# A change to a kernel

A Trainium2 kernel in raw Bass. Each change is traced through the code before it is run; then its result is given, and at the end why.

## The inputs

From the reference program:

~~~python
D_MODEL = 1024
BATCH = 1
SEQ = 256
DEPTH = 4
CHUNK = 64
N_MIXERS = 3
N_LAYERS_A = (DEPTH + 2) // 3
N_LAYERS_B = (DEPTH + 1) // 3
N_LAYERS_C = DEPTH // 3
RMS_EPS = 1e-6
N_MOD = 6
D_FF = -(-8 * D_MODEL // (3 * 256)) * 256
M_D_INNER = 2 * D_MODEL
M_HEAD_DIM = 64
M_HEADS = M_D_INNER // M_HEAD_DIM
M_GROUPS = 8
M_D_STATE = 128
M_D_CONV = 4
M_CONV_DIM = M_D_INNER + 2 * M_GROUPS * M_D_STATE
M_D_IN_PROJ = M_D_INNER + M_CONV_DIM + M_HEADS
R_HEAD_DIM = 64
R_HEADS = D_MODEL // R_HEAD_DIM
R_DECAY_LORA = max(32, int(round(1.8 * D_MODEL ** 0.5 / 32)) * 32)
R_AAA_LORA = max(32, int(round(1.8 * D_MODEL ** 0.5 / 32)) * 32)
R_GATE_LORA = max(32, int(round(0.6 * D_MODEL ** 0.8 / 32)) * 32)
R_GN_EPS = 64e-5
F_HEAD_DIM = 64
F_HEADS = D_MODEL // F_HEAD_DIM
Q_BLOCK = 128
kernel_name = 'hybrid_ssd_rwkv7_fox_adaln_trunk'
~~~

The reference program's inputs, by name, type and shape:

~~~text
x: float32 [1, 256, 1024]
c: float32 [1, 1024]
ada_w: float32 [4, 1024, 6144]
ada_b: float32 [4, 6144]
norm1_w: float32 [4, 1024]
norm2_w: float32 [4, 1024]
ffn_w1: float32 [4, 1024, 2816]
ffn_w3: float32 [4, 1024, 2816]
ffn_w2: float32 [4, 2816, 1024]
m_in_w: float32 [2, 1024, 6176]
m_conv_w: float32 [2, 4, 4096]
m_conv_b: float32 [2, 4096]
m_dt_bias: float32 [2, 32]
m_A_log: float32 [2, 32]
m_D: float32 [2, 32]
m_norm_w: float32 [2, 2048]
m_out_w: float32 [2, 2048, 1024]
r_mix: float32 [1, 6, 1024]
r_w_rkv: float32 [1, 3, 1024, 1024]
r_w0: float32 [1, 1024]
r_w1: float32 [1, 1024, 64]
r_w2: float32 [1, 64, 1024]
r_a0: float32 [1, 1024]
r_a1: float32 [1, 1024, 64]
r_a2: float32 [1, 64, 1024]
r_g1: float32 [1, 1024, 160]
r_g2: float32 [1, 160, 1024]
r_k_k: float32 [1, 1024]
r_k_a: float32 [1, 1024]
r_r_k: float32 [1, 16, 64]
r_lnx_w: float32 [1, 1024]
r_lnx_b: float32 [1, 1024]
r_out_w: float32 [1, 1024, 1024]
f_qkvf_w: float32 [1, 1024, 3088]
f_fgate_b: float32 [1, 16]
f_q_norm_w: float32 [1, 64]
f_k_norm_w: float32 [1, 64]
f_out_w: float32 [1, 1024, 1024]
~~~

## The kernel

This version passes the check below. Parts that the changes do not touch are left out, as marked.

~~~python
from contextlib import ExitStack
import math
import numpy as np
import concourse.bass as bass
from concourse import mybir
ALU = mybir.AluOpType
ACT = mybir.ActivationFunctionType
AX = mybir.AxisListType
F32 = mybir.dt.float32
F32R = mybir.dt.float32r
P = 128
D = 1024
S = 256
DEPTH = 4
KD = D // P
TT = S // P
# ... lines 17 to 24 left out
HD = 64
R_H = 16
LORA = 64
LORA_G = 160
CH = 64
# ... lines 30 to 69 left out
def trunk(nc, t, out):
    with ExitStack() as ctx:
        def sb(name, shape):
            return ctx.enter_context(nc.sbuf_tensor(name, shape, F32))
        def sem(name):
            return ctx.enter_context(nc.semaphore(name))
        base = -(-nc.sbuf_base // 32) * 32
        ARENA = 25600
        arena = sb("arena", [P, ARENA])
# ... lines 79 to 84 left out
        gate = sb("gate", [P, 2, KD])
# ... lines 86 to 93 left out
        after = sb("after", [P, P])
# ... lines 95 to 100 left out
        before_c = sb("before_c", [P, CH])
# ... lines 102 to 131 left out
        def carve(off, *dims):
            n = int(np.prod(dims))
            assert off + n <= ARENA, (off, n)
            v = arena[:, off:off + n]
            if len(dims) == 2:
                v = v.rearrange("p (a b) -> p a b", a=dims[0])
            elif len(dims) == 3:
                v = v.rearrange("p (a b c) -> p a b c", a=dims[0], b=dims[1])
            elif len(dims) == 4:
                v = v.rearrange("p (a b c d) -> p a b c d", a=dims[0], b=dims[1], c=dims[2])
            return v
        vrow = carve(8192, NVT, P)
        nsq = carve(0, KD, S)
# ... lines 145 to 171 left out
        r_dx, r_xsA, r_xsB, r_s, r_a, r_r, r_k, r_v = A8
        def unsplit(name, off, *shape):
            return nc.alloc_sbuf_tensor_at(name, [P, *shape], F32, offset=w_base + 4 * off)
        NE = 2 * R_H
        r_before, r_P = (unsplit(nm, 2048 * i, NE, CH) for i, nm in enumerate(("r_before", "r_P")))
        r_upto = carve(2048, NE, CH)
        r_KU = unsplit("r_KU", 4096, NE, 2, CH)
        r_Z = carve(16384, NE, CH)
        r_N, r_Arb, r_X = (carve(18432 + 2048 * i, NE, CH) for i in range(3))
        r_GH = arena[:, 18432:24576].rearrange("p (a e d) -> p e a d", a=3, e=NE)[:, :, 0:3:2, :]
        r_F2 = carve(8192, KD, HD)
        r_key_query = arena[:, 6144:14336].rearrange("p (a x) -> p a x", a=2)
        r_T = {c: carve(24576 + 512 * (c - 1), KD, HD) for c in (1, 2)}
        r_St = {c: carve(6144 + 512 * (c - 1), KD, HD) for c in (1, 2, 3)}
        r_F1 = carve(7680, KD, HD)
        r_hid = carve(18432, 3, S)
        r_vt = hT[:, :, :].rearrange("p a b -> p (a b)").rearrange("p (t d) -> p t d", t=TT)
        r_bt = arena[:, 0:2048].rearrange("p (t d) -> p t d", t=TT)
# ... lines 190 to 196 stand in the diff
        dve_full, dve_free = sem("dve_bank_full"), sem("dve_bank_free")
        aux_full, aux_free = sem("aux_bank_full"), sem("aux_bank_free")
        woven_full, woven_read = sem("woven_gates_full"), sem("woven_gates_read")
        acc_full, acc_free = sem("acc_full"), sem("acc_free")
        act_step, dve_step, pool_step = sem("act_step"), sem("dve_step"), sem("pool_step")
        landed = [sem(f"slot_landed{i}") for i in range(RING)]
        ada_used, unit_used = sem("ada_slot_used"), sem("unit_used")
        hi_ready, split_ready = sem("unit_hi_ready"), sem("unit_split_ready")
        h_hi_ready, h_split, g_hi_ready, g_split = sem("h_hi_ready"), sem("h_split"), sem("g_hi_ready"), sem("g_split")
        ident_ready = sem("identity_ready")
        wn_split = sem("narrow_weight_split")
        vcol_ready = sem("vectors_ready")
        consts, vec_landed, x_landed, row_landed = sem("consts"), sem("vectors_landed"), sem("x_landed"), sem("rows_landed")
        first_tap = sem("conv_first_tap")
        masks_ready, nbias_landed = sem("masks_ready"), sem("narrow_bias_landed")
        selectors_ready, pieces_ready = sem("selectors_ready"), sem("sum_pieces_ready")
# ... lines 213 to 218 stand in the diff
        dt_e, decay_ready = sem("dt_e"), sem("decay_rates_ready")
        xbc_silu, a_ready, gmat_ready = sem("xbc_silu"), sem("log_decay_ready"), sem("gmat_ready")
        z_ready, yz_ready, sq_ready, rs_ready, yn_ready = (sem("z_ready"), sem("yz_ready"), sem("sq_ready"),
                                                          sem("rs_ready"), sem("yn_ready"))
        yn_done = sem("yn_done")
        f_sq, f_rs, f_qk = sem("fox_sq"), sem("fox_rs"), sem("fox_qk_ready")
        f_max, f_exp, f_norm = sem("fox_max"), sem("fox_exp"), sem("fox_norm")
        xs_ready, xk_ready, k_scaled = sem("rwkv_xs_ready"), sem("rwkv_key_input_ready"), sem("rwkv_key_scaled")
        r_v2a, r_a2v = sem("rwkv_dve_to_act"), sem("rwkv_act_to_dve")
        r_v2p, r_a2p, inverse_ready = sem("rwkv_dve_to_pe"), sem("rwkv_act_to_pe"), sem("rwkv_first_inverse_ready")
        out_landed = sem("out_landed")
        r_gated = sem("rwkv_result_gated")
        ry_hi_ready, ry_split = sem("rwkv_y_hi_ready"), sem("rwkv_y_split")
        block = ctx.enter_context(nc.Block())
        loads, key_of = [], {}
        def add(key, *parts):
            key_of[key] = len(loads)
            loads.append(parts)
        def slot(n):
            return ring[:, n % RING, :]
        def rows(w, n0, nn):
            return w[:, n0:n0 + nn].rearrange("(k p) n -> p k n", p=P)
# ... lines 241 to 270 left out
        for l in range(DEPTH):
# ... lines 272 to 281 left out
                    if l == 0 and 3 <= i < 7:
                        load_ada(0, 13 + i)
# ... lines 284 to 294 stand in the diff
                    (slice(1024, 2048), t["r_g2"][0, 128:160], (0, 32), 0))
                for i in range(4):
# ... lines 297 to 315 left out
        rout0 = first_unit("rout", 0)
# ... lines 317 to 324 left out
        mark = {}
        def arrive(eng, key):
            n = key_of[key]
            eng.wait_ge(landed[n % RING], arrive_at[n])
            return n
        @block.tensor
        def _(pe):
            jobs = {"act": 0, "dve": 0, "aux": 0}
            def open_bank(who):
                n = jobs[who]
                if n >= 2:
                    pe.wait_ge(act_free if who == "act" else dve_free, n - 1)
                return (psum_act if who == "act" else psum_dve)[n % 2]
            def close_bank(who, last):
                jobs[who] += 1
                last.then_inc(act_full if who == "act" else dve_full, 1)
                return jobs[who]
            def open_two(who):
                n = jobs[who]
                if who == "aux":
                    if n >= 3:
                        pe.wait_ge(aux_free, n - 2)
                    return psum_acc[n % 4], psum_acc[(n + 1) % 4]
                if n:
                    pe.wait_ge(act_free if who == "act" else dve_free, n)
                banks = psum_act if who == "act" else psum_dve
                return banks[n % 2], banks[(n + 1) % 2]
            def close_two(who, first, second):
                jobs[who] += 2
                full = {"act": act_full, "dve": dve_full, "aux": aux_full}[who]
                first.then_inc(full, 1)
                second.then_inc(full, 1)
                return jobs[who]
# ... lines 358 to 368 left out
            def read_out(who, n):
                pe.wait_ge(act_free if who == "act" else dve_free, n)
            def all_read_out():
                if jobs["act"]:
                    pe.wait_ge(act_free, jobs["act"])
                if jobs["dve"]:
                    pe.wait_ge(dve_free, jobs["dve"])
            def mm(o, l, r, start=True, stop=True):
                return nc.tensor.matmul(o, l, r, start=start, stop=stop, skip_group_check=True)
# ... lines 378 to 383 left out
            def keep_busy(n):
                for _ in range(n):
                    mm(psum_acc[0][:, 0:S], ident[:, :], upto[:, 0:S])
            def freed(key, who):
                release[key_of[key]] = ({"act": act_full, "dve": dve_full}[who], jobs[who])
# ... lines 389 to 392 left out
            count = {"which": 0, "unit": 0, "unit_used": 0, "down": 0}
# ... lines 394 to 404 left out
            def down(key, nk, rhs, between, ready=None):
                d = count["down"]
                count["down"] += 1
                if d:
                    pe.wait_ge(acc_free, 4 * d)
# ... lines 410 to 426 left out
                for f in range(KD):
                    o, fs = place(f)
                    for k, stop in zip(range(2), (False, True)):
# ... lines 430 to 440 stand in the diff
                    pe.wait_ge(h_split, need)
                    count["h waited"] = need
                return h_hi2[count["which"]][:, k, r], h_lo[:, k, r]
            def two_tiles(who):
                b = open_bank(who)
# ... lines 446 to 457 left out
            def first_tiles(who, narrow=False, more=None):
                bn = None
                if narrow and who == "act":
                    if jobs["act"]:
                        pe.wait_ge(act_free, jobs["act"])
# ... lines 463 to 548 left out
            def sum_rows(pieces, turn):
                pe.wait_ge(pieces_ready, turn)
                b = open_bank("dve")
                for tt in range(TT):
                    last = tr(b[0:96, tt * P:(tt + 1) * P], pieces[:, tt, :].bitcast(F32))
                return close_bank("dve", last)
            norms = [0]
            def norm(l, which):
                bank = []
# ... lines 558 to 568 stand in the diff
                    close_bank("act", last)
                    if l and which == 0:
                        reduce_part(l, 2)
                    if count["down"]:
                        keep_busy(5 if which else 8 if l == 1 else 2)
                    norms[0] += 1
                    count["which"] = which
# ... lines 576 to 580 left out
            def x_out(j):
                pe.wait_ge(acc_free, 8 * DEPTH - 4 + j + 1)
# ... lines 583 to 601 left out
            def mamba(o):
# ... lines 603 to 609 left out
                if count["down"]:
                    pe.wait_ge(acc_free, 4 * count["down"])
# ... lines 612 to 690 left out
            def fox():
# ... lines 692 to 733 left out
                pe.wait_ge(acc_free, 4 * count["down"])
# ... lines 735 to 778 left out
            def rwkv():
# ... lines 780 to 794 left out
                w2 = slot(n)[:, 1024:2048]
# ... lines 796 to 804 left out
                close_bank("act", last)
                pe.wait_ge(xs_ready, 3)
                g1 = slot(arrive(pe, ("g1",)))[:, 0:1280].rearrange("p (k c) -> p k c", k=KD)
                b = open_bank("act")
                for k in range(KD):
                    mm(b[:, 0:S], g1[:, k, 0:P], r_xsG[:, k, :], k == 0, k == KD - 1)
                for k in range(KD):
# ... lines 812 to 826 stand in the diff
                        bk = open_bank("dve")
                    for k in range(KD):
                        last = mm(bk[:, u * S:(u + 1) * S], w[:, k, u * P:(u + 1) * P], r_xsB[:, k, :], k == 0, k == KD - 1)
# ... lines 830 to 835 stand in the diff
                two_tiles_raw(("rkv", 0, 0), "act", r_xsR)
                note("ksum")
                for j in range(4):
                    pe.wait_ge(r_a2p, j + 1)
                    b = open_bank("dve")
                    close_bank("dve", mm(b[:, :], halves[:, :], arena[:, 4096 + NB * j:4096 + NB * (j + 1)]))
# ... lines 842 to 844 left out
                def values(i):
                    two_tiles_raw(("rkv", 2, i), "act", hT)
                def turned(src):
                    for j in range(4):
                        b = open_bank("act")
                        for tt in range(TT):
                            for u in range(2):
                                last = tr(b[:, (2 * tt + u) * P:(2 * tt + u + 1) * P], src[:, 2 * j + u, tt * P:(tt + 1) * P])
                        close_bank("act", last)
                def bonus(j):
                    close_aux(mm(open_aux()[:, :], halves[:, :], arena[:, 8192 + NB * j:8192 + NB * (j + 1)]))
                KKd, Bi, Ki, Rd = r_s, r_xsA, r_k, r_r
                def half(i):
                    return slice(64 * i, 64 * i + 64)
                def tokens(c):
                    return slice(c * CH, (c + 1) * CH)
                def gram(who, pair, lh, rh):
                    b, last = open_two(who), [None, None]
                    for e in range(8):
                        k, tt = 4 * pair + e // 2, e % 2
                        for q in range(2):
                            for par in range(2):
                                c = tokens(2 * tt + par)
                                last[q] = mm(b[q][half(par), e * CH:(e + 1) * CH], lh[half(q), k, c], rh[half(q), k, c])
                    return close_two(who, *last)
                def each(who, pair, lh, rh):
                    b, last = open_two(who), [None, None]
                    for turn in range(2):
                        for e in range(8):
                            for s in range(2):
                                pr = half(turn ^ s)
                                E = 8 * (2 * pair + s) + e
                                last[s] = mm(b[s][pr, e * CH:(e + 1) * CH], lh[pr, E, :], rh(pr, E))
                    return close_two(who, *last)
                def both(pair, lh):
                    n = jobs["aux"]
                    pe.wait_ge(aux_free, n)
                    for e in range(8):
                        k, tt = 4 * pair + e // 2, e % 2
                        for q in range(2):
                            b = psum_acc[(n + 2 * (e // 4) + q) % 4]
                            for par in range(2):
                                c = tokens(2 * tt + par)
                                o = b[half(par), e % 4 * P:(e % 4 + 1) * P].rearrange("p (a d) -> p a d", a=2)
                                last = mm(o, lh[half(q), k, c], r_key_query[half(q), :, k * S + c.start:k * S + c.stop])
                            if e % 4 == 3:
                                close_aux(last)
                def value(pr, E):
                    h = 2 * (4 * (E // 16) + E % 8 // 2) + E // 8 % 2
                    return r_vt[pr, E % 2, h * HD:(h + 1) * HD]
                pe.wait_ge(acc_free, 4 * count["down"])
                grown, N_read, P_read, X_read = {}, {}, {}, {}
                def product(lv, pair):
                    if lv == 1:
                        read_out("act", N_read[pair])
                        pe.wait_ge(inverse_ready, 2 * pair + 2)
                    else:
                        pe.wait_ge(aux_free, grown[pair])
                    b, last = open_two("dve"), [None, None]
                    for i in range(8):
                        for odd in range(2):
                            E = 16 * pair + 2 * i + odd
# ... lines 907 to 909 left out
                    for s in range(2):
                        b = open_bank("act")
                        for m in range(4):
                            E = 8 * (2 * pair + s) + 2 * m
                            last = tr(b[:, m * P:(m + 1) * P], r_Z[:, E:E + 2, :].rearrange("p e d -> p (e d)"))
                        X_read[pair] = close_bank("act", last)
                def grow(lv, pair):
                    read_out("dve", P_read[pair])
                    read_out("act", X_read[pair])
                    b, last = open_two("aux"), [None, None]
                    for i in range(8):
                        for h in range(2):
                            for odd in range(2):
# ... lines 923 to 957 stand in the diff
                note("chunks")
                for pair in range(2):
                    pe.wait_ge(aux_free, grown[pair])
                    for hf, who in enumerate(("act", "dve")):
                        b, last = open_two(who), [None, None]
                        for turn in range(2):
                            for e in range(4):
                                for s in range(2):
                                    pr = half(turn ^ s)
                                    E = 8 * (2 * pair + s) + 4 * hf + e
# ... lines 968 to 973 stand in the diff
                    for k in range(KD):
                        for n, (lh, rh) in enumerate(terms):
                            for s, c in enumerate(chunks):
                                tt, pr = c // 2, half(c % 2)
                                for q in range(2):
                                    h = 2 * k + q
                                    last[s] = mm(banks[s][half(q), k * HD:(k + 1) * HD], lh(pr, h, tt), rh(pr, h, tt),
# ... lines 981 to 986 left out
                G, H = by_entry(r_GH[:, :, 0, :]), by_entry(r_GH[:, :, 1, :])
# ... lines 988 to 990 left out
                turned = close_two("dve", *chunk_round(open_two("dve"), (2, 1), (G, by_head(r_bt))))
# ... lines 992 to 1008 left out
                close_bank("dve", chunk_round((b,), (3,), (G, by_entry(r_Arb)))[0])
                shifted = jobs["dve"]
                def outer(banks, chunks):
                    last = [None, None]
                    for turn in range(2):
                        for k in range(KD):
                            for s, c in enumerate(chunks):
# ... lines 1016 to 1050 stand in the diff
            b = open_bank("act")
            close_bank("act", tr(b[:, 0:KD], vrow[0:KD, 0, :], KD))
            pe.wait_ge(masks_ready, 1)
            keep_busy(26)
# ... lines 1055 to 1083 left out
        def _(dve):
# ... lines 1085 to 1087 left out
            def tell(ins, s=dve_step, hold=True):
                counts[s.name] = counts.get(s.name, 0) + 1
                ins.then_inc(s, 1)
                if hold:
                    dve.wait_ge(s, counts[s.name])
            def take():
                dve.wait_ge(dve_full, job[0] + 1)
                return psum_dve[job[0] % 2]
            def give(ins):
                job[0] += 1
                ins.then_inc(dve_free, 1)
                dve.wait_ge(dve_free, job[0])
# ... lines 1100 to 1107 left out
            def flat(v):
                return v.rearrange("p a b -> p (a b)")
            def col(name, i, n=1):
                return vcol[:, COL[name] + i:COL[name] + i + n]
            def wide(name, i, n=KD):
                return col(name, i, n).unsqueeze(2).broadcast_to([P, n, S])
# ... lines 1114 to 1201 left out
            norms = [0]
            split_norms = [0]
            def norm(l, which):
                n = KD * norms[0]
                norms[0] += 1
                dve.wait_ge(rstd_ready, norms[0])
# ... lines 1208 to 1220 left out
                dve.wait_ge(wdt_landed, 16 * i)
                tell(V.tensor_copy(wn_hi[:, :, 0:width], wnar[:, :, 0:width]))
                tell(V.tensor_tensor(wn_lo[:, :, 0:width], wnar[:, :, 0:width], wn_hi[:, :, 0:width].bitcast(F32), ALU.subtract), wn_split)
# ... lines 1224 to 1237 stand in the diff
                def low(i):
                    v = slice(2 * i, 2 * i + 2)
                    dve.wait_ge(g_hi_ready, KF // 2 * l + i + 1)
                    tell(V.tensor_tensor(flat(g_lo[:, v, :]), gx[:, i % 3, :], flat(g_hi[:, v, :]).bitcast(F32), ALU.subtract), g_split, hold=False)
                stream(f0 + UNITS)
                for i in range(KF // 2):
                    stream(f0 + 4 * i + 2 + UNITS)
                    b = take()
                    dve.wait_ge(act_free, mark[("ffn", l)][0] + i + 1)
# ... lines 1247 to 1257 left out
            def mamba(o):
# ... lines 1259 to 1306 left out
                for h in range(M_H):
                    if h >= 4 and h % 2 == 0:
                        pair_out((h - 4) // 2)
                    dve.wait_ge(act_free, a0 + h + 1)
# ... lines 1311 to 1315 left out
                def gated(g):
# ... lines 1317 to 1319 left out
                    else:
                        dve.wait_ge(act_free, mark[("zdone", o, g)][0])
# ... lines 1322 to 1395 left out
            def rwkv():
# ... lines 1397 to 1429 left out
                for k in range(KD):
                    if k % 2 == 0:
                        dve.wait_ge(act_free, m0 + 4 + k)
# ... lines 1433 to 1448 left out
                def query(j, s=dve_step):
                    dve.wait_ge(act_free, mark["rproj"][0] + (j + 1 if j < 3 else 6))
# ... lines 1451 to 1457 left out
                def bonus(j):
                    b = take_aux()
                    v = flat(r_v[:, 2 * j:2 * j + 2, :])
                    give_aux(V.tensor_tensor(v, v, b[:, :], ALU.mult))
# ... lines 1462 to 1467 left out
                def both(pair, near, near_mask, far):
                    for i in range(2):
                        for q in range(2):
                            b = take_aux()[:, :].rearrange("p (e a d) -> p e a d", e=4, a=2)
                            E = slice(8 * (2 * pair + q) + 4 * i, 8 * (2 * pair + q) + 4 * i + 4)
                            tell(V.tensor_tensor(near[:, E, :], b[:, :, 0, :], every(near_mask, 4), ALU.mult))
                            give_aux(V.tensor_tensor(far[:, E, :], b[:, :, 1, :], every(upto_c[:, :], 4), ALU.mult))
                def first_inverses(pair):
                    both(pair, r_Z, level[:, 0, :], r_Arb)
                    for u in (2 * pair, 2 * pair + 1):
                        tell(V.tensor_tensor(unit(r_Z, u), unit(r_Z, u), every(eye_c[:, :]), ALU.add), inverse_ready)
                def product(lv, pair):
                    for h in range(2):
                        b = take()
                        give(V.tensor_tensor(unit(r_P, 2 * pair + h), blocks(b), every(level[:, lv, :]), ALU.mult))
                def grow(pair):
                    for odd in range(2):
# ... lines 1485 to 1521 stand in the diff
                for c in (2, 1):
                    b = take()
                    give(V.tensor_tensor(r_T[c][:, :, :], blocks(b), every(eye_c[:, :]), ALU.add))
                b = take_aux()
                give_aux(V.tensor_tensor(r_F2[:, :, :], blocks(b), ending(2), ALU.mult))
# ... lines 1527 to 1533 left out
                for c, rest in ((1, r_F1), (2, r_F2)):
                    stream(rout0 + c)
                    b = take_aux()
                    tell(V.tensor_tensor(r_St[c + 1][:, :, :], blocks(b), ending(c), ALU.mult))
# ... lines 1538 to 1543 stand in the diff
                    dve.wait_ge(act_free, mark["chunks"][0] + 4 + c + 1)
                    give(V.tensor_tensor(r_k[:, :, cs], r_k[:, :, cs], blocks(b), ALU.add))
                for j in range(4):
# ... lines 1547 to 1568 stand in the diff
            for rounded, exact in ((ident_r, ident[:, :]), (neg_r, neg[:, 0:P]), (sel_r, sel[:, :])):
                tell(V.tensor_copy(rounded[:, :], exact), selectors_ready)
# ... lines 1571 to 1599 left out
        def _(act):
# ... lines 1601 to 1603 left out
            def tell(ins, s=act_step, hold=True):
                counts[s.name] = counts.get(s.name, 0) + 1
                ins.then_inc(s, 1)
                if hold:
                    act.wait_ge(s, counts[s.name])
            def take():
                act.wait_ge(act_full, job[0] + 1)
                return psum_act[job[0] % 2]
            def give(ins):
                job[0] += 1
                ins.then_inc(act_free, 1)
                act.wait_ge(act_free, job[0])
            def flat(v):
                return v.rearrange("p a b -> p (a b)")
            def col(name, i):
                return vcol[:, COL[name] + i:COL[name] + i + 1]
# ... lines 1620 to 1638 left out
            norms = [0]
            def log_exp_table():
                nc.scalar.preload_act_table_set("natural_log_exp_and_others")
            def norm(l, which):
                for j in range(3):
                    if norms[0]:
                        act.wait_ge(acc_free, 4 * norms[0] - 3 + j)
                    tell(A(flat(nsq[:, 2 * j:2 * j + 2, :]), flat(x[:, 2 * j:2 * j + 2, :]), ACT.Square), nsq_ready, hold=False)
                if norms[0]:
                    act.wait_ge(seventh_ready, norms[0])
                tell(A(nsq[:, 6, :], x[:, 6, :], ACT.Square), nsq_ready, hold=False)
                if norms[0]:
                    act.wait_ge(acc_free, 4 * norms[0])
# ... lines 1652 to 1658 left out
                for k in range(KD):
                    act.wait_ge(t_ready, KD * norms[0] + k + 1)
# ... lines 1661 to 1666 left out
            def ffn(l):
                f0 = first_unit("up", l, 0, 0)
                def high(i):
                    act.wait_ge(dve_free, mark[("ffn", l)][1] + i + 1)
# ... lines 1671 to 1790 left out
            def fox():
# ... lines 1792 to 1800 left out
                def inv_rms(i):
                    act.wait_ge(dve_free, mark["fox"][1] + i + 1 + (i >= 5))
# ... lines 1803 to 1819 left out
                for p in range(R_H // 2 + 2):
# ... lines 1821 to 1827 left out
                    if p >= 2:
                        for h in (2 * p - 4, 2 * p - 3):
                            b = take()
                            if p >= 4:
                                act.wait_ge(dve_full, d0 + p - 3)
# ... lines 1833 to 1838 stand in the diff
                give(A(r_hid[64:128, 0, :], b[64:128, 0:S], ACT.Copy))
                b = take()
                tell(A(r_hgS[:, 0, :], b[:, 0:S], ACT.Sigmoid))
                give(A(r_hgS[0:32, 1, :], b[0:32, S:2 * S], ACT.Sigmoid))
                for j in range(4):
                    for dst, w in ((r_s, "r_w0"), (r_a, "r_a0")):
# ... lines 1845 to 1849 left out
                def features(dst, j):
                    b = take()
                    give(A(flat(dst[:, 2 * j:2 * j + 2, :]), b[:, :], ACT.Copy))
                def tokens(dst):
                    for j in range(4):
                        b = take()
                        give(A(dst[:, :, 256 * j:256 * j + 256], b[:, :].rearrange("p (t d) -> p t d", t=TT), ACT.Copy))
# ... lines 1857 to 1859 left out
                for j in range(4):
                    act.wait_ge(k_scaled, j + 1)
                    if j == 0:
                        act.wait_ge(dve_free, mark["kproj"][1] + 4)
# ... lines 1864 to 1866 left out
                for j in range(4):
                    act.wait_ge(dve_free, mark["ksum"][1] + j + 1)
# ... lines 1869 to 1871 left out
                tell(A(flat(r_dx), flat(r_dx), ACT.Exp, scale=-E_HALF), r_a2v)
                features(r_raw, 1)
                features(r_raw, 2)
                def blocks(b):
                    return b[:, :].rearrange("p (e d) -> p e d", e=8)
                def powers(pair):
# ... lines 1878 to 1885 stand in the diff
                    for u in (2 * pair, 2 * pair + 1):
                        b = take()
                        give(A(r_KU[:, 8 * u:8 * u + 8, 1, :], blocks(b), ACT.Copy))
                def key_tokens():
                    for j in range(4):
                        b = take()
                        for q in range(2):
                            E = 16 * (j // 2) + 8 * q + 4 * (j % 2)
# ... lines 1894 to 1919 stand in the diff
                for c in range(NC):
                    b = take()
                    give(A(r_k[:, :, c * CH:(c + 1) * CH], blocks(b), ACT.Copy))
# ... lines 1923 to 1938 stand in the diff
                    give(A(v, b[:, :], ACT.Ln, scale=1.0 / HD, bias=epsc[:, 1:2]))
                    tell(A(v, v, ACT.Exp, scale=-0.5), r_a2v)
                for j in range(4):
                    act.wait_ge(r_gated, j + 1)
                    v = slice(2 * j, 2 * j + 2)
                    tell(A(flat(ry_hi[:, v, :]), flat(r_k[:, v, :]), ACT.Copy), ry_hi_ready)
# ... lines 1945 to 1991 left out
        def _(pool):
            G = nc.gpsimd
# ... lines 1994 to 2022 left out
            wide = carve(12288, 8, P)
# ... lines 2024 to 2042 left out
            for l in range(1, DEPTH):
                pool.wait_ge(acc_free, 8 * l - 4)
# ... lines 2045 to 2086 left out
~~~

## The check

Each version is built for the chip and then run in the instruction-level simulator with its race detector on. The run must end, and the outputs must be finite and agree with the reference within bounds. A version can fail by a data race, a semaphore race, a deadlock, NaN or inf, wrong values, a read of memory that it has not written, or a refusal by the build. The simulator fills memory that was never written with NaN and refuses most reads of bytes that still belong to an earlier tile. The race detector takes semaphore waits and drains, with what follows from them, as order. Queue order serves between TensorE's matmuls and transposes, except in the row-tile case below; on another engine it does not order a compute instruction's write after an earlier compute instruction's read, whatever the distance. It also counts as data races, when nothing orders them, two engines on one PSUM bank and 32-partition quadrant, reads included; two matmuls from different row tiles of one tiling mode into one bank and quadrant; and two Pool instructions in which different Q7 cores both read or both write the same 16 partitions, the cores being counted from each operand's start partition. A wait on an engine's compute instruction covers its earlier compute instructions. Most reads of SBUF or PSUM bytes last written under another tensor's name are refused, padding included.

## Change 1, to the kernel above

~~~diff
--- before.py
+++ after.py
@@ -190,7 +190,7 @@
         r_kt = arena[:, 4096:6144].rearrange("p (t d) -> p t d", t=TT)
         r_xsR, r_xsG = r_v, carve(21504, KD, S)
         r_raw, r_E = unsplit("r_raw", 4096, KD, S), unsplit("r_E", 6144, KD, S)
-        r_gate = carve(16384, KD, S)
+        r_gate = r_xsA
         r_hgS = sb("r_hgS", [P, 2, S])
         part_rows = sb("part_rows", [P, S])
         act_full, act_free = sem("act_bank_full"), sem("act_bank_free")
@@ -213,6 +213,7 @@
         c_landed, qkw_landed, d_landed, dskip_ready = sem("c_landed"), sem("qk_norm_landed"), sem("d_skip_landed"), sem("d_skip_ready")
         cond_ready, seventh_ready = sem("cond_ready"), sem("seventh_tile_updated")
         mod_ready = [sem(f"mod_ready{i}") for i in range(2)]
+        pair_added = sem("square_pair_added")
         nsq_ready, rstd_ready, t_ready, h_ready = sem("norm_squares_ready"), sem("rstd_ready"), sem("scaled_ready"), sem("h_ready")
         rows_act, rows_dve = sem("rows_from_act"), sem("rows_from_dve")
         wdt_landed = sem("narrow_weight_landed")
@@ -284,11 +285,11 @@
             elif l % 3 == 1:
                 for i in range(2):
                     load_cols(add, ("rkv", 1, i), t["r_w_rkv"][0, 1], i * 256)
+                add(("g1",), (slice(0, 1280), rows(t["r_g1"][0], 0, LORA_G), P, LORA_G))
                 add(("lora",), (slice(0, 512), rows(t["r_w1"][0], 0, LORA), P, LORA),
                     (slice(512, 1024), rows(t["r_a1"][0], 0, LORA), P, LORA),
                     (slice(1024, 2048), t["r_w2"][0], (0, 64), 0),
                     (slice(1024, 2048), t["r_a2"][0], (64, 128), 0))
-                add(("g1",), (slice(0, 1280), rows(t["r_g1"][0], 0, LORA_G), P, LORA_G))
                 for j, i in [(1, 2), (1, 3)] + [(j, i) for j in (0, 2) for i in range(4)]:
                     load_cols(add, ("rkv", j, i), t["r_w_rkv"][0, j], i * 256)
                 add(("g2",), (slice(0, 1024), t["r_g2"][0, 0:128], (0, 128), 0),
@@ -430,11 +431,8 @@
                         last = mm3(o, (w[k][0][:, fs], w[k][1][:, fs]), rhs(ends[k]), False, stop)
                     if f % 2:
                         last.then_inc(acc_full, 1)
-                    if f == 5:
-                        between(0)
-                        between(1)
-                between(2)
-                between(3)
+                for j in range(4):
+                    between(j)
             def h_parts(k, r=slice(0, S)):
                 need = KD * (count.get("split norms", 0) - 1) + k + 1
                 if need > count.get("h waited", 0):
@@ -558,11 +556,12 @@
                 def pair(j):
                     if not bank:
                         bank.append(open_bank("act"))
-                    if j == 3 and count["down"]:
-                        pe.wait_ge(acc_free, 4 * count["down"] - 3)
-                        keep_busy(1)
-                    for k in (2 * j, 2 * j + 1):
-                        pe.wait_ge(nsq_ready, 5 * norms[0] + (j + 1 if j < 3 else k - 2))
+                    added = count["down"] and j < 2
+                    if added:
+                        pe.wait_ge(pair_added, 2 * (count["down"] - 1) + j + 1)
+                    for k in (2 * j,) if added else (2 * j, 2 * j + 1):
+                        if not added:
+                            pe.wait_ge(nsq_ready, 5 * norms[0] + (j + 1 if j < 3 else k - 2))
                         last = mm(bank[0][:, 0:S], ones[:, :], nsq[:, k, :], k == 0, k == KD - 1)
                     if j < 3:
                         return
@@ -812,15 +811,7 @@
                     last = mm(b[0:32, S:2 * S], g1[:, k, P:LORA_G], r_xsG[:, k, :], k == 0, k == KD - 1)
                 close_bank("act", last)
                 freed(("g1",), "act")
-                read_out("act", mark["rwkv"][0] + 2)
                 for j in range(4):
-                    b, last = open_two("act"), [None, None]
-                    for u in range(2):
-                        c = (2 * j + u) * P
-                        for m in range(2):
-                            pr = slice(64 * m, 64 * m + 64)
-                            last[m] = mm(b[m][:, u * S:(u + 1) * S], w2[pr, c:c + P], r_hid[pr, 0, :])
-                    close_two("act", *last)
                     key, u = ("rkv", 1, 2 + j // 2), j % 2
                     if u == 0:
                         w = slot(arrive(pe, key)).rearrange("p (k c) -> p k c", k=KD)
@@ -830,6 +821,14 @@
                     if u:
                         close_bank("dve", last)
                         freed(key, "dve")
+                    read_out("act", mark["rwkv"][0] + 2)
+                    b, last = open_two("act"), [None, None]
+                    for u in range(2):
+                        c = (2 * j + u) * P
+                        for m in range(2):
+                            pr = slice(64 * m, 64 * m + 64)
+                            last[m] = mm(b[m][:, u * S:(u + 1) * S], w2[pr, c:c + P], r_hid[pr, 0, :])
+                    close_two("act", *last)
                 freed(("lora",), "act")
                 pe.wait_ge(xs_ready, 4)
                 note("rproj")
@@ -923,35 +922,52 @@
                                 last[odd] = mm(b[odd][half(h), i * CH:(i + 1) * CH], r_X[half(odd), 16 * pair + 2 * i + h, :],
                                                r_P[half(odd), 16 * pair + 8 * h + i, :])
                     grown[pair] = close_two("aux", *last)
-                def ahead_of_growth(lv):
-                    if lv in (2, 3):
+                def gate_pair(j):
+                    n = arrive(pe, ("g2",))
+                    b = open_bank("act")
+                    cc = [slice((2 * j + u) * P, (2 * j + u + 1) * P) for u in range(2)]
+                    for u in range(2):
+                        mm(b[:, u * S:(u + 1) * S], slot(n)[:, 0:1024][:, cc[u]], r_hgS[:, 0, :], u == 0, False)
+                    for u in range(2):
+                        last = mm(b[:, u * S:(u + 1) * S], slot(n)[0:32, 1024:2048][:, cc[u]], r_hgS[0:32, 1, :], False, True)
+                    mark["gate", j] = close_bank("act", last)
+                def between_pairs(lv):
+                    if lv in (3, 4):
                         pe.wait_ge(r_v2p, 4)
-                        both(lv - 2, Ki)
-                    if lv < 5:
-                        values(lv - 1)
-                        return
-                    bonus(0)
-                    bonus(1)
-                    each("act", 0, r_before, value)
-                    each("act", 1, r_before, value)
+                        both(lv - 3, Ki)
+                    if lv < 4:
+                        values(lv)
+                    elif lv == 4:
+                        gate_pair(2)
+                    else:
+                        turned(r_s)
+                        bonus(0)
+                        bonus(1)
                 def behind_growth(lv):
-                    if lv in (2, 3, 4):
-                        turned((r_k, r_s, r_v)[lv - 2])
-                    elif lv == 5:
+                    if lv == 1:
+                        turned(r_xsA)
+                    elif lv < 4:
+                        gate_pair(lv - 2)
+                    elif lv == 4:
+                        turned(r_v)
+                    else:
+                        turned(r_k)
+                        each("act", 0, r_before, value)
+                        each("act", 1, r_before, value)
                         bonus(2)
                         bonus(3)
                 pe.wait_ge(r_v2p, 2)
                 both(0, Bi)
                 N_read[0] = gram("act", 0, KKd, Bi)
                 two_tiles_raw(("rkv", 0, 3), "act", r_xsR)
+                values(0)
+                N_read[1] = gram("act", 1, KKd, Bi)
                 pe.wait_ge(r_v2p, 3)
                 both(1, Bi)
-                N_read[1] = gram("act", 1, KKd, Bi)
-                turned(r_xsA)
                 for lv in range(1, 6):
                     product(lv, 0)
+                    between_pairs(lv)
                     product(lv, 1)
-                    ahead_of_growth(lv)
                     grow(lv, 0)
                     grow(lv, 1)
                     behind_growth(lv)
@@ -968,6 +984,8 @@
                                     last[s] = mm(b[s][pr, e * P:(e + 1) * P], r_Z[pr, E, :], r_KU[pr, E, :, :].rearrange("p a d -> p (a d)"))
                         close_two(who, *last)
                 mark["solved"] = jobs["dve"]
+                gate_pair(3)
+                freed(("g2",), "act")
                 all_read_out()
                 def chunk_round(banks, chunks, *terms):
                     last = [None, None]
@@ -1016,35 +1034,23 @@
                                 qr = half(turn ^ s)
                                 last[s] = mm(banks[s][qr, k * HD:(k + 1) * HD], r_St[c][qr, k, :], Rd[qr, k, tokens(c)])
                     return last
-                n = arrive(pe, ("g2",))
-                def gate_pair(j):
-                    b = open_bank("act")
-                    cc = [slice((2 * j + u) * P, (2 * j + u + 1) * P) for u in range(2)]
-                    for u in range(2):
-                        mm(b[:, u * S:(u + 1) * S], slot(n)[:, 0:1024][:, cc[u]], r_hgS[:, 0, :], True, False)
-                        last = mm(b[:, u * S:(u + 1) * S], slot(n)[0:32, 1024:2048][:, cc[u]], r_hgS[0:32, 1, :], False, True)
-                    mark["gate", j] = close_bank("act", last)
                 read_out("dve", shifted - 1)
                 close_two("dve", *outer(open_two("dve"), (1, 2)))
-                gate_pair(0)
                 pe.wait_ge(aux_free, third)
                 read_out("dve", shifted)
                 b = open_bank("dve")
                 close_bank("dve", outer((b,), (3,))[0])
-                gate_pair(1)
                 pe.wait_ge(aux_free, jobs["aux"])
                 note("gn")
                 read_out("dve", jobs["dve"])
                 for j in range(4):
                     b = open_bank("dve")
                     close_bank("dve", mm(b[:, :], halves[:, :], arena[:, 12288 + NB * j:12288 + NB * (j + 1)]))
-                    if j % 2:
-                        gate_pair(2 + j // 2)
-                freed(("g2",), "act")
                 for j in range(4):
                     pe.wait_ge(r_a2p, 4 + j + 1)
                     b = open_bank("act")
                     close_bank("act", mm(b[:, :], halves[:, :], arena[:, NB * j:NB * (j + 1)]))
+                keep_busy(7)
                 down(("rout",), KD, lambda k: (ry_hi[:, k, :], ry_lo[:, k, :]), norm(1, 1), lambda k: pe.wait_ge(ry_split, k // 2 + 1))
             pe.wait_ge(ident_ready, 1)
             pe.wait_ge(c_landed, 16)
@@ -1224,14 +1230,17 @@
             res = [0]
             def residual(g, units):
                 for j in range(4):
-                    if j == 1:
-                        stream(units)
                     dve.wait_ge(acc_full, 4 * res[0] + j + 1)
                     for u in range(2):
                         k = 2 * j + u
                         tell(V.scalar_tensor_tensor(out=x[:, k, :], in0=psum_acc[j][:, u * S:(u + 1) * S], scalar=gate[:, g, k:k + 1],
                                                     in1=x[:, k, :], op0=ALU.mult, op1=ALU.add),
                              acc_free if u else seventh_ready if j == 3 else dve_step, hold=False)
+                    if j in (1, 2) and res[0] + 1 < 2 * DEPTH:
+                        k = 2 * j - 2
+                        dve.wait_ge(nsq_ready, 5 * norms[0] + j)
+                        tell(V.tensor_tensor(nsq[:, k, :], nsq[:, k, :], nsq[:, k + 1, :], ALU.add), pair_added, hold=False)
+                stream(units)
                 res[0] += 1
             def ffn(l):
                 f0 = first_unit("up", l, 0, 0)
@@ -1485,37 +1494,39 @@
                         b = take_aux()
                         v = r_Z[:, 16 * pair + odd:16 * pair + 16:2, :]
                         give_aux(V.tensor_tensor(v, v, blocks(b), ALU.add))
-                def ahead_of_growth(lv):
-                    if lv == 1:
+                def between_pairs(lv):
+                    if lv == 2:
                         tell(V.tensor_tensor(flat(r_a), flat(r_raw), flat(r_k), ALU.mult))
-                        tell(V.tensor_tensor(r_a[:, :, :], r_a[:, :, :], wide("r_r_k", 0), ALU.mult))
-                    elif lv in (2, 3):
-                        both(lv - 2, r_before, before_c[:, :], r_upto)
+                        tell(V.tensor_tensor(flat(r_k), flat(r_k), flat(r_E), ALU.mult))
+                        tell(V.tensor_tensor(r_a[:, :, :], r_a[:, :, :], wide("r_r_k", 0), ALU.mult), r_v2p)
+                    elif lv in (3, 4):
+                        both(lv - 3, r_before, before_c[:, :], r_upto)
                     elif lv == 5:
                         bonus(0)
                         bonus(1)
-                def behind_growth(lv):
-                    if lv == 1:
-                        tell(V.tensor_tensor(flat(r_k), flat(r_k), flat(r_E), ALU.mult), r_v2p)
-                    elif lv == 5:
-                        bonus(2)
-                        bonus(3)
+                def gated_bonus(j):
+                    dve.wait_ge(act_free, mark["gate", j])
+                    for k in (2 * j, 2 * j + 1):
+                        tell(V.scalar_tensor_tensor(out=r_v[:, k, :], in0=r_v[:, k, :], scalar=col("r_lnx_b", k), in1=r_gate[:, k, :],
+                                                    op0=ALU.add, op1=ALU.mult))
                 first_inverses(0)
                 query(3, r_v2p)
                 first_inverses(1)
                 for lv in range(1, 6):
                     product(lv, 0)
+                    between_pairs(lv)
                     product(lv, 1)
-                    ahead_of_growth(lv)
                     grow(0)
                     grow(1)
-                    behind_growth(lv)
+                bonus(2)
+                bonus(3)
                 def ending(c):
                     return pend[:, :, c:c + 1].broadcast_to([P, KD, HD])
                 for pair in range(2):
                     for u in (2 * pair, 2 * pair + 1):
                         b = take()
                         give(V.tensor_copy(r_GH[:, 8 * u + 4:8 * u + 8, :, :], b[:, :].rearrange("p (e a d) -> p e a d", e=4, a=2)))
+                gated_bonus(0)
                 for c, dst in ((0, r_St[1]), (1, r_F1)):
                     b = take_aux()
                     give_aux(V.tensor_tensor(dst[:, :, :], blocks(b), ending(c), ALU.mult))
@@ -1538,6 +1549,8 @@
                     give_aux(V.tensor_tensor(r_St[c + 1][:, :, :], r_St[c + 1][:, :, :], rest[:, :, :], ALU.add))
                 shifted(3)
                 stream(rout0 + 3)
+                for j in range(1, 4):
+                    gated_bonus(j)
                 for c in range(1, NC):
                     b = take()
                     cs = slice(c * CH, (c + 1) * CH)
@@ -1547,22 +1560,19 @@
                     b = take()
                     v = flat(r_k[:, 2 * j:2 * j + 2, :])
                     give(V.scalar_tensor_tensor(out=v, in0=b[:, :], scalar=-1.0 / HD, in1=v, op0=ALU.mult, op1=ALU.add))
-                    if j < 2:
-                        stream(rout0 + 4 + j)
+                    for k in (2 * j, 2 * j + 1):
+                        tell(V.scalar_tensor_tensor(out=r_gate[:, k, :], in0=r_k[:, k, :], scalar=col("r_lnx_w", k), in1=r_gate[:, k, :],
+                                                    op0=ALU.mult, op1=ALU.mult))
+                stream(rout0 + 5)
                 def low(j):
                     v = slice(2 * j, 2 * j + 2)
                     dve.wait_ge(ry_hi_ready, j + 1)
                     tell(V.tensor_tensor(flat(ry_lo[:, v, :]), flat(r_k[:, v, :]), flat(ry_hi[:, v, :]).bitcast(F32), ALU.subtract), ry_split, hold=False)
                 for j in range(4):
                     dve.wait_ge(r_a2v, 8 + j)
-                    v = flat(r_k[:, 2 * j:2 * j + 2, :])
-                    tell(V.tensor_tensor(v, v, flat(r_dx[:, 2 * j:2 * j + 2, :]), ALU.mult))
-                    for u in range(2):
-                        k = 2 * j + u
-                        tell(V.tensor_scalar(r_k[:, k, :], r_k[:, k, :], col("r_lnx_w", k), col("r_lnx_b", k), ALU.mult, ALU.add))
-                    tell(V.tensor_tensor(v, v, flat(r_v[:, 2 * j:2 * j + 2, :]), ALU.add))
-                    dve.wait_ge(act_free, mark["gate", j])
-                    tell(V.tensor_tensor(v, v, flat(r_gate[:, 2 * j:2 * j + 2, :]), ALU.mult), r_gated)
+                    v = slice(2 * j, 2 * j + 2)
+                    tell(V.tensor_tensor(flat(r_k[:, v, :]), flat(r_gate[:, v, :]), flat(r_dx[:, v, :]), ALU.mult))
+                    tell(V.tensor_tensor(flat(r_k[:, v, :]), flat(r_k[:, v, :]), flat(r_v[:, v, :]), ALU.add), r_gated)
                     low(j)
                 stream(rout0 + KD + UNITS - 3)
             dve.wait_ge(masks_ready, 1)
@@ -1833,6 +1843,7 @@
                             give(A(fpT[:, h % 4, :], b[:, 0:384], ACT.Copy))
                 stream(first_unit("fout", 0) + KD + UNITS - 2)
             def rwkv():
+                nc.scalar.preload_act_table_set("sigmoid_and_others")
                 b = take()
                 give(A(r_hid[0:64, 0, :], b[0:64, 0:S], ACT.Tanh))
                 b = take()
@@ -1878,8 +1889,8 @@
                     for u in (2 * pair, 2 * pair + 1):
                         b = take()
                         give(A(r_N[:, 8 * u:8 * u + 8, :], blocks(b), ACT.Copy))
-                def inverse_turned():
-                    for u in range(4):
+                def inverse_turned(pair):
+                    for u in (2 * pair, 2 * pair + 1):
                         b = take()
                         give(A(r_X[:, 8 * u:8 * u + 8, :], blocks(b), ACT.Copy))
                 def before_values(pair):
@@ -1894,26 +1905,36 @@
                             ins = A(r_KU[:, E:E + 4, 0, :].rearrange("p (k t) d -> p t k d", t=TT),
                                     b[:, :].rearrange("p (t k q d) -> p q t k d", t=TT, k=2, q=2)[:, q], ACT.Copy)
                             give(ins) if q else tell(ins)
+                def gate_out(j):
+                    b = take()
+                    give(A(flat(r_gate[:, 2 * j:2 * j + 2, :]), b[:, :], ACT.Copy))
                 powers(0)
                 features(r_raw, 3)
+                features(r_v, 0)
                 powers(1)
-                tokens(r_bt)
                 for lv in range(1, 6):
-                    inverse_turned()
-                    if lv < 5:
-                        features(r_v, lv - 1)
-                    if lv == 2:
-                        tokens(r_kt)
-                    elif lv == 3:
+                    inverse_turned(0)
+                    if lv < 4:
+                        features(r_v, lv)
+                    elif lv == 4:
+                        gate_out(2)
+                    else:
                         key_tokens()
+                    inverse_turned(1)
+                    if lv == 1:
+                        tokens(r_bt)
+                    elif lv < 4:
+                        gate_out(lv - 2)
                     elif lv == 4:
                         tokens(r_vt)
-                    elif lv == 5:
+                    else:
+                        tokens(r_kt)
                         before_values(0)
                         before_values(1)
                 for u in range(4):
                     b = take()
                     give(A(r_GH[:, 8 * u:8 * u + 4, :, :], b[:, :].rearrange("p (e a d) -> p e a d", e=4, a=2), ACT.Copy))
+                gate_out(3)
                 act.wait_ge(dve_full, mark["solved"])
                 rwkv_done[0] = True
                 stream(rout0 + 2)
@@ -1923,16 +1944,9 @@
                     if c % 2:
                         stream(rout0 + 3 + c // 2)
                 stream(rout0 + UNITS)
-                def gate_out(j):
-                    b = take()
-                    give(A(flat(r_gate[:, 2 * j:2 * j + 2, :]), b[:, :], ACT.Copy))
-                gate_out(0)
-                gate_out(1)
                 for j in range(4):
                     act.wait_ge(dve_free, mark["gn"][1] + j + 1)
                     tell(A(flat(r_dx[:, 2 * j:2 * j + 2, :]), flat(r_k[:, 2 * j:2 * j + 2, :]), ACT.Square), r_a2p)
-                    if j % 2:
-                        gate_out(2 + j // 2)
                 for j in range(4):
                     b = take()
                     v = flat(r_dx[:, 2 * j:2 * j + 2, :])
~~~

### Trace

1. The hunks, in order.
 - `r_gate` moves from `carve(16384, KD, S)` to `r_xsA`.
 - A semaphore `pair_added` is added.
 - The load of `g1` moves ahead of `lora`.
 - `down` calls `between(0..3)` after all f.
 - `norm.pair` waits on `pair_added` for j<2 and multiplies one tile per pair.
 - In the TensorE rwkv, the w2 matmuls move behind the rkv 1 matmuls of each j.
 - `gate_pair`, `between_pairs` and `behind_growth` reorder the act jobs.
 - `gate_pair` now uses start `u == 0`, with both `slot(n)[:, 0:1024]` matmuls issued first.
 - `keep_busy(7)` is added before the output product.
 - `residual` adds square pairs on VectorE.
 - VectorE rwkv gets `between_pairs` and `gated_bonus`, and the final arithmetic is refactored.
 - ScalarE gets a table preload and a matching job order.

2. Load order. The stream is now rkv1(0), rkv1(1), g1, lora, rkv1(2), and so on. TensorE uses lora first (r_hid, with `n` and `w2 = slot(n)` in an earlier place), then g1. `arrive` indexes by key, so the slot numbers follow. Releases are now g1 after its `close_bank("act")` and lora after the w2 loop. Could the ring hold up? rkv 1,2 and 1,3 follow lora in the list. Release of rkv(1,2) comes at j=1, before lora's. The loader of slot n+RING waits for release of n. Lora at index a is freed after rkv(1,3) at a+2 is used. This needs only RING greater than 2; `UNITS` and RING are unprinted, but the old order had lora even earlier and held it over the same two units. That closes.

3. w2 reorder on TensorE. Before, `read_out("act", mark["rwkv"][0] + 2)` stood before the loop; now it is inside, before `open_two("act")`, in each j. Its threshold is constant, so repeats are harmless. The act jobs keep the same order (tanh, copy, sigmoid pair, then pairs). VectorE dve jobs are now produced before act pair j. At j=0 and j=2, `open_bank("dve")` may wait for dve_free of earlier jobs. The VectorE reader of k at k%2==0 waits `act_free, m0 + 4 + k`. Does VectorE need act pair j before taking dve bank j? The kproj dve jobs here are two in this loop (u==1), with the earlier two (rkv 1,0 and 1,1) preceding. `open_bank` for n needs dve_free >= n-1. VectorE's order between waiting m0+4+k and taking the kproj banks lies in left-out lines. If VectorE takes banks first, all go ahead. If it takes them after, job 3 of four waits for job 1 to be freed, which formerly fell in the same position relative to pairs except for one: before, pair j was issued before job j, now after. The job for units 2 opens at j=0, and needs the first job's freeing. If VectorE consumed kproj banks only after some act pair there would be a stall; the act waits `dve_free, mark["kproj"][1] + 4` later, with `k_scaled`. The deciding lines are unprinted, so no fault can be claimed from them.

4. `down`/`norm`. Which buffer does the VectorE add touch? `nsq[:, k, :]` with k=0 at j=1 and k=2 at j=2. It waits `nsq_ready >= 5*norms[0] + j`. ScalarE writes pair 0 with count 5n+1 and pair 1 with 5n+2. norms[0] on VectorE counts norms already done. At the first residual (after norm 0) norms[0]=1, giving 6 and 7, while ScalarE's pair 0 in norm 1 is increment 5*1+1=6. Equal. The last residual is guarded by `res[0] + 1 < 2 * DEPTH`: no following norm there. TensorE: `count["down"]` is 1 within the norm after the first down if it is already incremented; it is incremented at the top of `down`. Thresholds are 2*0+0+1=1 and 2. VectorE increments once for j=1 and once for j=2. Equal.

5. Does that wait form a cycle? ScalarE squares pair 0 after `acc_free >= 4*norms-3+0` =1, which VectorE gives on j=0's u=1. VectorE at j=1 does its residual, then waits for nsq 6: satisfied once ScalarE gets there, unless ScalarE is waiting on something VectorE does later. Its earlier work belongs to the preceding mixer. TensorE calls `between(0)` only after all f, so `acc_full` has all been issued. That removes the wait from the middle of the product, and no cycle exists.

6. Ordering of nsq reuse. In a norm after a `down`, TensorE reads nsq 0 after pair_added, and nsq 1 is read only by VectorE. The next norm's ScalarE write of nsq 1 comes after acc_free of a later residual, which VectorE increments after the add in its queue. Queue order alone does not serve for a write after an earlier read across engines, but the check says a wait on an engine's compute instruction covers its earlier compute instructions. For j=3, ScalarE waits on `seventh_ready` and acc_free. `norm` needs rstd, which follows TensorE's matmuls. These matmuls wait on nsq 1..5 of the norm: pair 2 still uses `nsq_ready 5n+3`, and j==3 k=6 and 7 give 5n+4 and 5n+5. Removed: `pe.wait_ge(acc_free, 4*count-3); keep_busy(1)`. That wait protected `psum_acc[0]`, written by keep_busy. Later `keep_busy(5...)` after the norm matmuls writes `psum_acc[0]`. By then TensorE has waited for nsq 5n+5, issued after ScalarE's acc_free 4n, so it is covered.

7. `nsq` overlaps the arena (offset 0, 2048 columns). At the rwkv norm the down input is `ry_hi`/`ry_lo`, and r_dx is at A8. ScalarE already wrote nsq there; the VectorE add touches the same bytes only after that. At the added `keep_busy(7)` before `down`: it writes `psum_acc[0]`, columns 0:S. Who last read psum_acc[0]? The aux jobs; TensorE waits `pe.wait_ge(aux_free, jobs["aux"])` before note("gn"), and no aux job follows. `down` starts with fresh matmuls after `acc_free, 4*d`. That closes.

8. TensorE job order against ScalarE for act. TensorE: gram0 (2), rkv0,3 (1), values(0) (1), gram1 (2). ScalarE: powers(0), features r_raw 3, features r_v 0, powers(1). Matches. Level lv: product(lv,0) gives 2 jobs of transposes → inverse_turned(0). between: lv 1–3 values(lv) → features r_v lv; lv 4 gate_pair(2) → gate_out(2); lv 5 turned(r_s) → key_tokens. product(lv,1) → inverse_turned(1). behind: lv1 turned(r_xsA) → tokens(r_bt); 2,3 gate_pair 0,1 → gate_out 0,1; lv4 turned(r_v) → r_vt; lv5 turned(r_k) → r_kt, then each twice → before_values. Then r_GH's four, gate_pair(3) → gate_out(3). All match. `open_two` inside gram1 waits act_free n with n even or odd; fine, since banks are n%2.

9. r_xsA as destination. Bi = r_xsA is read by gram and both up to both(1,Bi), and turned(r_xsA) at lv 1. gate_out(0) writes columns of r_xsA at lv 2 after take of a later act_full, whose TensorE increment follows those reads: ordered. VectorE readers of r_xsA (none printed after) precede query/inverses. gate_out(0) writes r_gate tiles 0–1 while nothing else touches it.

10. Moved reads of r_k, r_s, r_a. r_k = Ki, scaled by r_E on VectorE in lv 2 between pairs. r_k's product `r_a = r_raw*r_k` is first, and r_a's second multiplication raises r_v2p to 4. Counting: earlier waits 2 and 3, query(3) gives one of them; the old increment to 4 was the r_k multiply. Now the third instruction increments, and earlier held `tell`s cover r_k. TensorE waits 4 at lv 3 before both(0,Ki). r_raw at 4096 on overlay w_base shares with r_KU (`unsplit("r_KU", 4096...)`): before_values writes r_KU at lv 5, well after lv 2.

11. r_key_query = arena 6144:14336 as two halves; r_k within it is read by `both` at lv 3,4, turned(r_k) at lv 5. r_s = KKd is turned at lv 5; key_tokens, in r_KU, reads it. Now `r_kt` = arena 4096:6144, written at lv 5. What lived at 4096:6144? The A8 layout is unprinted, yet `mm(... arena[:, 4096 + NB*j ...])` for ksum and `turned(r_s)` earlier suggest r_s lies there or r_xsB. In the old order tokens(r_kt) at lv 2 preceded key_tokens from r_s at lv 3, so r_kt did not cover r_s. r_bt at 0:2048 is written after turned(r_xsA). If r_dx is there, that is as before in sequence. r_vt is hT, used by values(3) at lv 3 as input; tokens(r_vt) at lv 4 follows it.

12. bonus: TensorE bonus reads arena 8192+NB*j = r_a, VectorE multiplies r_v. bonus(0),(1) at lv 5 between pairs: TensorE issues after turned(r_s), and r_v transposed at lv 4 before. VectorE's bonus writes r_v after take_aux: TensorE's transposes precede the matmul. Aux order: lv 3: TensorE both(0,Ki) 4 jobs between products, then grow; VectorE the same. lv 5: bonus 0,1, grow 0, grow 1, bonus 2,3. VectorE: same. Aux free need in product: `grown[pair]`. For `both`, `aux_free, n` with n = all earlier aux, including grow(lv-1,1): VectorE finishes it before product(lv,0). Fine. But r_F2 = carve(8192) and r_before's use: each("act") reads r_before after both at 4, with aux waits: `product(5,0)` waits grown[0] from lv 4, beyond both(1). Covered.

13. r_Z is read by product(lv,1) on TensorE while VectorE only writes after grow. Also r_upto = carve(2048, 32, 64) spans 2048:4096, written by VectorE at lv 3,4. Previously lv 2,3. r_raw/r_E are on other storage. If r_xsA sits at 2048:4096, r_upto would overwrite it. The A8 order is r_dx, r_xsA, r_xsB, r_s, r_a, r_r, r_k, r_v. Known positions: ksum reads 4096; r_a is 8192 (bonus); key_query 6144:14336 with a=2 halves begins 6144 and 10240 and holds both Rd and Ki. With eight buffers in steps of 2048: r_dx 0, r_xsA 2048, r_xsB 4096, r_s 6144, r_a 8192, r_r 10240, r_k 12288, r_v 14336. This agrees with dx squares at `arena[NB*j]`, r_k at 12288 in "gn", and r_a at 8192. Is it consistent with key_query? Halves at 6144 (r_s = KKd) and 10240 (r_r = Rd), each 2048 used: yes.

14. So r_xsA is arena 2048:4096, exactly `r_upto = carve(2048, NE, CH)`, 32*64=2048 columns. VectorE writes r_upto by `both(lv - 3, r_before, before_c, r_upto)` at lv 3 and 4. gate_out(0) writes r_gate tiles 0–1 = 2048:2560 at lv 2, gate_out(1) 2560:3072 at lv 3, and gate_out(2) 3072:3584 at lv 4. r_upto entries 0–15 are 2048:3072, written at lv 3, and 16–31 are 3072:4096 at lv 4. Is r_upto consumed before? It holds the masked query-key gram used by the later chunk round, after the solve. So gate columns and r_upto collide if both are alive. Could r_xsA be elsewhere? Before, r_gate at 16384 reused r_Z after the solve, consistent with the need for a free place. A permuted A8 is possible, since its defining line is unprinted: the constants fix r_dx 0, r_a 8192, r_k 12288 and r_xsB or another at 4096.

15. Testing the alternative: r_bt at 0:2048 and r_kt at 4096:6144 are filled from transposes; old r_upto was written at lv 2, after `turned(r_xsA)`, which in the old order stood before lv 1, matching a design where r_upto reuses r_xsA's bytes at 2048. But r_xsA might equally lie at 16384, r_Z's place? No: r_Z is written by first_inverses(0) while `both(1, Bi)` still reads r_xsA, so r_xsA cannot be at 16384. Nor at 18432–24576, where r_N, r_Arb, r_X are filled at that time, and hT is separate. Left are 2048, or 0, 4096, 14336. r_dx takes 0, and r_v is plausibly 14336. So 2048 is indicated.

16. Consequence. gate_out(0) at lv 2 is ordered before VectorE's lv 3 r_upto write? VectorE's write waits for aux_full of both(0,Ki), issued after product(3,0), whose `read_out("act", ...)` thresholds or open_bank waits cover act job gate 0. gate_out(1) at lv 3 writes 2560:3072 after grow; VectorE's r_upto write of entries 8–15 came earlier. The final read of r_upto in the chunk round would be the gate's values, and r_gate tiles 0–1 would hold gram values. Those are finite. gate_out(1) against VectorE's earlier r_upto write: ScalarE takes gate bank 1 after TensorE's grow, which waited on `read_out("dve", P_read)` of products issued after both on VectorE, so ordered.

17. gate_out(2) at lv 4 between pairs writes 3072:3584, while VectorE's both(1, ...) writes r_upto entries 16–23, 3072:3584, in the same window. TensorE issues both(1,Ki) then gate_pair(2), with nothing making ScalarE wait for VectorE's far writes: `open_bank("act")` waits act_free only. This would be an unordered pair of writes: a race.

18. Check against design intent: r_upto must be read after solved. `terms` with r_upto stand in left-out lines; a write-write race does not depend on that. The whole finding rests on r_xsA at 2048, inferred and not printed. The inference would be defeated if A8 assigned r_xsA to 14336 and r_v to 2048; but r_v, as bonus storage, lives to the end and would collide with r_upto already in the passing kernel. r_xsA at 14336, r_v in a non-arena place such as A8's unprinted eighth, stays possible: `A8` may be a list with r_v at 2048 excluded only. r_v must outlive r_upto, so r_v is neither at 2048.

19. Correction to step 15: r_xsR is r_v, read by rkv 0 while r_xsA lives, so both are distinct. With eight consecutive places 0..14336, r_v not at 2048, and r_dx, r_xsB/r_s, r_a, r_r, r_k placed by 0, 4096/6144, 8192, 10240, 12288, r_xsA is left 2048 or 14336. Natural tuple order gives 2048.

20. Forecast: the semaphores, job orders and norm counts close. The place that decides is r_gate on r_xsA, whose bytes are most likely those of r_upto. gate_out(2) on ScalarE and the VectorE far writes of both(1) are then unordered, met before wrong values. A data race is the likely first failure, with the unprinted A8 line as the remaining doubt.

Verdict before the run: it fails with a data race (chance of passing: 35 in 100).

### Result

The version failed with a data race.

~~~text
RaceCondition: Single-core race (core 0)
WRITE(arena) without proper synchronization with prior op WRITE(arena) which is DVE instruction #780, but this WRITE is only synchronized with DVE instructions through #776.
Prior Instruction I-16502 : DVE TensorTensor wait:S[dve_step]>=338 out=[dt.float32@arena_set+3072:[[25600, 128], [1, 256]]] in=[dt.float32@psum_acc0_set+64:[[512, 128], [128, 4], [1, 64]], dt.float32@upto_c_set:[[64, 128], [0, 4], [1, 64]]] op=AluOpType.mult  update:S[aux_bank_free]++1
Current Instruction I-20435 : ACT Activation wait:S[act_bank_full]>=131 out=[dt.float32@arena_set+3072:[[25600, 128], [1, 512]]] in=[dt.float32@psum_act0_set:[[512, 128], [1, 512]], 0, 1, 0] func=ActivationFunctionType.Copy  update:S[act_bank_free]++1
~~~

## Trying a fix

Step 17 found it: at level 4 `gate_out(2)` (ACT) and the `far` write of `both(1, ...)` (DVE #780) meet at arena 3072, and `r_gate = r_xsA` set it off. A repair needs bytes unused until the gates' last read: `r_Z`'s, after the solve.

~~~diff
--- before.py
+++ after.py
@@ -191,5 +191,5 @@
         r_xsR, r_xsG = r_v, carve(21504, KD, S)
         r_raw, r_E = unsplit("r_raw", 4096, KD, S), unsplit("r_E", 6144, KD, S)
-        r_gate = r_xsA
+        r_gate = carve(16384, KD, S)
         r_hgS = sb("r_hgS", [P, 2, S])
         part_rows = sb("part_rows", [P, S])
@@ -938,7 +938,5 @@
                     if lv < 4:
                         values(lv)
-                    elif lv == 4:
-                        gate_pair(2)
-                    else:
+                    elif lv == 5:
                         turned(r_s)
                         bonus(0)
@@ -947,9 +945,7 @@
                     if lv == 1:
                         turned(r_xsA)
-                    elif lv < 4:
-                        gate_pair(lv - 2)
                     elif lv == 4:
                         turned(r_v)
-                    else:
+                    elif lv == 5:
                         turned(r_k)
                         each("act", 0, r_before, value)
@@ -985,5 +981,6 @@
                         close_two(who, *last)
                 mark["solved"] = jobs["dve"]
-                gate_pair(3)
+                for j in range(4):
+                    gate_pair(j)
                 freed(("g2",), "act")
                 all_read_out()
@@ -1917,16 +1914,12 @@
                     if lv < 4:
                         features(r_v, lv)
-                    elif lv == 4:
-                        gate_out(2)
-                    else:
+                    elif lv == 5:
                         key_tokens()
                     inverse_turned(1)
                     if lv == 1:
                         tokens(r_bt)
-                    elif lv < 4:
-                        gate_out(lv - 2)
                     elif lv == 4:
                         tokens(r_vt)
-                    else:
+                    elif lv == 5:
                         tokens(r_kt)
                         before_values(0)
@@ -1935,5 +1928,6 @@
                     b = take()
                     give(A(r_GH[:, 8 * u:8 * u + 4, :, :], b[:, :].rearrange("p (e a d) -> p e a d", e=4, a=2), ACT.Copy))
-                gate_out(3)
+                for j in range(4):
+                    gate_out(j)
                 act.wait_ge(dve_full, mark["solved"])
                 rwkv_done[0] = True
~~~

All four gate jobs now follow TensorE's last printed reads of `r_Z`, so ScalarE's `act_full` wait orders its writes after them, and `r_upto` is left alone. Both engines lose the same three jobs from the levels and gain them after `r_GH`, so the counts match. `gated_bonus(0)` waits for a gate that needs nothing later from VectorE. The remaining risks are a left-out reader of `r_Z` in the chunk rounds, or a second fault of the large change. Chance of passing: 77 in 100.

The patched version failed with a data race.

~~~text
RaceCondition: Single-core race (core 0)
READ(arena) without proper synchronization with prior op WRITE(arena) which is Activation instruction #507, but this READ is only synchronized with Activation instructions through #506.
Prior Instruction I-20545 : ACT Activation wait:S[act_bank_full]>=161 out=[dt.float32@arena_set+12416:[[25600, 128], [256, 8], [1, 64]]] in=[dt.float32@psum_act0_set:[[512, 128], [1, 512]], 0, 1, 0] func=ActivationFunctionType.Copy  update:S[act_bank_free]++1
Current Instruction I-16651 : DVE TensorTensor wait:S[act_bank_free]>=157 out=[dt.float32@arena_set+12416:[[25600, 128], [256, 8], [1, 64]]] in=[dt.float32@arena_set+12416:[[25600, 128], [256, 8], [1, 64]], dt.float32@psum_dve0_set:[[512, 128], [1, 512]]] op=AluOpType.add  update:S[dve_bank_free]++1
~~~

### A second try, on top of the first

The first fault is gone; the first patch fell short on a count. VectorE's add of chunk 2 into `r_k` (arena 12416) waits for `act_bank_free` 157, but ScalarE's copy of it takes `act_bank_full` 161. The wait is `mark["chunks"][0] + 4 + c + 1`, so the mark is 150. The two `open_two("act")` of `note("chunks")` give jobs 151 to 154. Four gate jobs, 155 to 158, now stand before the chunk copies 159 to 162. Change 1 put `gate_pair(3)` there and left the 4, so it was one short already; the patch made that four. Chunk 1 is likely covered because TensorE waited for job 160 before opening a bank for job 162. A repair must count the gates: 4 becomes 8, which keeps the gates early enough for `gated_bonus(0)`.

~~~diff
--- before.py
+++ after.py
@@ -1552,5 +1552,5 @@
                     b = take()
                     cs = slice(c * CH, (c + 1) * CH)
-                    dve.wait_ge(act_free, mark["chunks"][0] + 4 + c + 1)
+                    dve.wait_ge(act_free, mark["chunks"][0] + 8 + c + 1)
                     give(V.tensor_tensor(r_k[:, :, cs], r_k[:, :, cs], blocks(b), ALU.add))
                 for j in range(4):
~~~

The waits become 160, 161 and 162 for chunks 1 to 3, exactly the jobs of their copies. None exceeds the last copy, and those ScalarE jobs need nothing that VectorE does after the waits, so no deadlock is expected. The printed job marks `rproj`, `ksum` and `gn` count jobs before the gates or VectorE banks. What remains is a fault in the rewritten tail or in `pair_added`, which these runs may not have reached. Chance of passing: 82 in 100.

The patched version passed the check.

The run confirms that `r_Z`'s bytes serve for the gates and that 8 counts them; the patched version was not run on a chip. It cures both faults but gives up gate jobs inside the levels. The first forecast's "so the counts match" holds between TensorE's and ScalarE's job lists only: VectorE's wait after `mark["chunks"]` still counted no gate. No run tested the 8 or the moved `r_gate` alone. The account of chunk 1 is marked likely, as those TensorE lines are left out.

## Why change 1 failed

The rule comes from the check: two engines' writes to the same bytes need an order through semaphores. TensorE issues `both(1, Ki)`, then `gate_pair(2)`, whose `open_bank("act")` waits for ScalarE only.

A chip would be harmed: the Trainium skill's overview says engines run in parallel and synchronize only through semaphores. Even in order, the lv 3 far writes replace gate tiles 0 and 1, which `gated_bonus(0)` reads.

Before the change `r_gate` lay at 16384 and was filled after the solve.

The second fault has its own rule: a wait for a count covers the jobs up to that count. Each job of the same count put between a mark and the awaited job raises the constant by one. Before the change no gate came between the mark and the chunk copies, so 4 was right.

The trace in hindsight. Steps 14 and 17 decided it; the offset in the first message agrees with 2048 for r_xsA, which steps 13 to 19 inferred because A8 is left out.

Step 9's "while nothing else touches it" does not hold up to the gates' read: r_upto entries 0 to 7 share columns 2048 to 2559, as step 14 then found.

Step 20 is false where it says "the semaphores, job orders and norm counts close". After `note("chunks")` come four act jobs, then `gate_pair(3)`, so chunk c of r_k needed `+ 5 + c + 1` in change 1, where `+ 4 + c + 1` stood. With four gates there the patched version needs 8. Whether the change's own shortfall of one would have failed alone was not run.

Step 3's doubt rested on left-out lines, and the pass shows no stall there.

To carry over. When a buffer is renamed onto an older one or its fill is moved, list every carve over those columns and its writes and reads in the new window. When a bank job is inserted between a mark and an awaited job, recount each wait that reaches that job by a constant added to the mark.
